# A change to a kernel

A Trainium2 kernel in raw Bass. Each change is traced through the code before it is run; then its result is given, and at the end why.

## The inputs

From the reference program:

~~~python
D_MODEL = 1024
BATCH = 1
SEQ = 256
DEPTH = 2
GRID_W = 64
CTX_LEN = 256
N_EVEN = (DEPTH + 1) // 2
N_ODD = DEPTH // 2
EPS = 1e-6
ROPE_HEAD_DIM = 64
ROPE_FREQS = ROPE_HEAD_DIM // 4
ROPE_BASE = 10000.0
SC_WIDTH = D_MODEL // 2
DA_HEADS = 4
DA_HEAD_DIM = ROPE_HEAD_DIM
DA_V_DIM = 2 * DA_HEAD_DIM
DA_QK_WIDTH = DA_HEADS * 2 * DA_HEAD_DIM
DA_WIDTH = DA_HEADS * DA_V_DIM
Q_BLOCK = 128
EVEN_SPLITS = (SC_WIDTH, 2 * SC_WIDTH, 3 * SC_WIDTH, 3 * SC_WIDTH + DA_QK_WIDTH, 3 * SC_WIDTH + 2 * DA_QK_WIDTH)
EVEN_IN = 3 * SC_WIDTH + 2 * DA_QK_WIDTH + DA_WIDTH
EVEN_OUT = SC_WIDTH + DA_WIDTH
POOL_WINDOWS = (2, 4, 8, 16)
POOL_RADII = tuple(w // 2 for w in POOL_WINDOWS)
POOL_GROUPS = 4
POOL_WIDTH = D_MODEL // 2
POOL_GROUP_DIM = POOL_WIDTH // POOL_GROUPS
RET_HEADS = 4
RET_QK_DIM = ROPE_HEAD_DIM
RET_V_DIM = 2 * RET_QK_DIM
RET_QK_WIDTH = RET_HEADS * RET_QK_DIM
RET_WIDTH = RET_HEADS * RET_V_DIM
RET_CHUNK = 128
ODD_OUT = POOL_WIDTH + RET_WIDTH
CHUNK = 64
def setup_inputs(seed=0):
    out = dict(first_inputs(seed))
    for name, value in second_inputs(seed + 1).items():
        if name != "x":
            out[name + "_2"] = value
    return out
def setup_inputs(seed=0):
    import zlib
    import numpy as np
    out = dict(_drawn_inputs(seed))
    spreads = {}
    factors = {'da_q_norm': 8.0,
     'da_k_norm': 8.0,
     'da_lq1': 8.0,
     'da_lk1': 8.0,
     'da_lq2': 8.0,
     'da_lk2': 8.0,
     'da_subln_g': 5.304,
     'pool_scale': 5.709,
     'ret_gn_g': 8.0,
     'ffn_conv_b': 8.0,
     'gdn_norm_w_2': 8.0,
     'hgrn_lb_logits_2': 8.0,
     'hgrn_norm_w_2': 8.0,
     'gla_w_gk2_2': 3.185,
     'gla_b_gk_2': 8.0,
     'gla_norm_w_2': 22.282}
    for name, (base, spread) in spreads.items():
        noise = np.random.default_rng([zlib.crc32(name.encode()), seed]).standard_normal(out[name].shape)
        drawn = base * np.exp(spread * noise) if base else spread * noise
        out[name] = __import__('jax').numpy.asarray(drawn.astype(out[name].dtype))
    for name, factor in factors.items():
        out[name] = (out[name] * factor).astype(out[name].dtype)
    return out
~~~

## The kernel

This version passes the check below. Parts that the changes do not touch are left out, as marked.

~~~python
import math
from contextlib import ExitStack, contextmanager
import numpy as np
import concourse.bass as bass
from concourse import mybir
from concourse.alu_op_type import AluOpType as ALU
F32 = mybir.dt.float32
F32R = mybir.dt.float32r
U32 = mybir.dt.uint32
ACT = mybir.ActivationFunctionType
AX_X = mybir.AxisListType.X
P = 128
D = 1024
KC = D // P
T = 256
# ... lines 16 to 22 left out
SLOTS = 4
AHEAD = SLOTS - 1
PARTS = (8, 8, 6)
BANKS = 4
# ... lines 27 to 30 left out
HG = 8
# ... lines 32 to 44 left out
class Signal:
# ... lines 46 to 52 left out
    def inc(self, by=1):
        self._of("sent")[1] += by
        return self.sem, by
    def sent(self):
        return self.sem, self._value("sent") + self.ahead
    def due(self, who, n=1):
        self._of(who)[1] += n
        return self.sem, self._value(who) + self.ahead
    def free(self, who, n=1):
        self._of(who)[1] += n
        return self.sem, self._value(who)
    def seen(self, who, back=0):
        return self.sem, self._value(who) + self.ahead - back
@contextmanager
def repeat(eng, trips, *counts):
    with eng.Fori(0, trips) as i:
        for s, who, per in counts:
            t = s._of(who)
            t[0], t[1], t[2], t[3] = t[0] + t[1], 0, i, per
        yield i
    for s, who, per in counts:
        t = s._of(who)
        assert t[1] == per, (who, t, per)
        t[0], t[1], t[2] = t[0] + per * trips, 0, None
def build(nc, a, out, stop=None):
    with ExitStack() as ctx:
# ... lines 79 to 83 left out
        def signal(name, ahead=0):
            s = Signal(ctx.enter_context(nc.semaphore(name)), ahead)
            signals.append(s)
            return s
# ... lines 88 to 90 left out
        X = sb("X", [P, KC, 2 * T])
        M = sb("M", [P, KC, T])
        R = sb("R", [P, 8, 512])
        W = sb("W", [P, 8, 512])
        VC, NV = vector_columns()
        vec = sb("vec", [P, NV])
        ident, ones, halves, swap = (sb(n, [P, P]) for n in ("ident", "ones", "halves", "swap"))
# ... lines 98 to 107 left out
        small = sb("small", [P, 160])
        eps = sb("eps", [P, 2])
        credit = sb("credit", [P, 16])
        with nc.sbuf_tensor("Pj", [P, 24, 2 * T], F32) as Pj:
# ... lines 112 to 119 left out
        P2 = Pj[:, :, :].rearrange("p c (a t) -> p (c a) t", a=2)
# ... lines 121 to 125 left out
        gb = psum("gb", [P, BANKS, 512])
        mb = psum("mb", [P, 3, 512])
        sbank = psum("sbank", [P, 512])
# ... lines 129 to 141 left out
        gemm_out = signal("gemm_out")
        gemm_taken = signal("gemm_taken", BANKS)
        dve_step = signal("dve_step")
        act_step = signal("act_step")
        stored = signal("stored")
        silu_c_ready = signal("silu_c_ready")
        mod_turned = signal("mod_turned")
        mod_ready = signal("mod_ready")
        sq_ready = signal("sq_ready")
# ... lines 151 to 156 stand in the diff
        centred = signal("centred")
        normed = signal("normed")
        affine = signal("affine")
# ... lines 160 to 166 stand in the diff
        gn_sum = signal("gn_sum")
        gn_rs = signal("gn_rs")
        gn_y = signal("gn_y")
        gn_hi = signal("gn_hi")
# ... lines 171 to 211 left out
        def _(sp):
            sp.dma_start(vec[:, :], a["vec"]).then_inc(*vec_in.inc(16))
            start = 0
            for name, n, kind in plan:
                down = name.startswith("down")
                src = a[name]
                def load(chunk, part, slot, after):
# ... lines 219 to 222 left out
                    sp.dma_start(raw[:, slot, 0:blocks, :].rearrange("p k n -> p (k n)"),
                                 of[:, part * KC * P:(part * KC + blocks) * P]).then_inc(loaded[slot].sem, 16)
# ... lines 225 to 232 left out
                if start == 0:
                    sp.dma_start(X[:, :, :], a["x"]).then_inc(*x_in.inc(16))
                with sp.Fori(0, (n - peel) // per) as i:
                    for u in range(per):
                        g, t = start + peel + u - SLOTS, peel + u
                        by, first = used(g)
# ... lines 239 to 241 left out
        def _(pool):
# ... lines 243 to 247 left out
            nc.gpsimd.memset(ones[:, :], 1.0).then_inc(*const_made.inc())
# ... lines 249 to 252 left out
            def load(t, u):
                pool.dma_start(mod_ring[u], a["mod_later"][bass.ds(t, 1)].rearrange("a p n -> p (a n)")).then_inc(mod_loaded[u].sem, 16)
# ... lines 255 to 279 left out
        def split_hi(act, slot):
# ... lines 281 to 283 left out
            act.wait_ge(*gemm_out.seen("act"))
            nc.scalar.activation(w_hi[:, slot], raw[:, slot], ACT.Identity).then_inc(*hi_ready.inc())
# ... lines 286 to 298 left out
        act_counts = ((hi_ready, "sent", BANKS), *((loaded[s], "act", 16) for s in range(SLOTS)), (gemm_out, "act", BANKS),
                      (gemm_taken, "act", BANKS))
        dve_counts = ((lo_ready, "sent", BANKS), (hi_ready, "dve", BANKS), (gemm_out, "dve", BANKS), (gemm_taken, "dve", BANKS))
        def act_tile(act, tiles=1, wait=False):
            for _ in range(tiles):
                split_hi(act, ahead["act"].next())
                here = gemm_out.due("act")
            if wait:
                act.wait_ge(*here)
        def dve_tile(dve, tiles=1):
# ... lines 309 to 320 left out
        def pe_group(pe, first, n, ready):
            for u in range(first, first + AHEAD):
                pe.wait_ge(*lo_ready.due("pe"))
                pe.wait_ge(*gemm_taken.free("pe"))
            for k in range(KC):
                ready(k)
                for u in range(first, first + AHEAD):
                    last = pe_block(gb[:, u % BANKS, 0:n], u % SLOTS, k, Xs[:, k, 0:n], Xs[:, KC + k, 0:n], k == 0, k == KC - 1)
                    if k == KC - 1:
                        last.then_inc(*gemm_out.inc())
        def pe_features(pe, tiles, n, ready=None):
            def tile(u):
                pe.wait_ge(*lo_ready.due("pe"))
                pe.wait_ge(*gemm_taken.free("pe"))
                for k in range(KC):
                    last = pe_block(gb[:, u % BANKS, 0:n], u % SLOTS, k, Xs[:, k, 0:n], Xs[:, KC + k, 0:n], k == 0, k == KC - 1)
                last.then_inc(*gemm_out.inc())
# ... lines 338 to 343 left out
                with repeat(pe, (tiles - peel) // SLOTS, (gemm_out, "sent", SLOTS), (gemm_taken, "pe", SLOTS), (lo_ready, "pe", SLOTS)):
                    for u in range(SLOTS):
                        tile(u)
        def pe_tokens(pe, tiles, n):
            with repeat(pe, tiles // SLOTS, (gemm_out, "sent", SLOTS), (gemm_taken, "pe", SLOTS), (lo_ready, "pe", SLOTS)):
                for u in range(0, SLOTS, 2):
                    pe.wait_ge(*lo_ready.due("pe", 2))
                    pe.wait_ge(*gemm_taken.free("pe", 2))
                    per = n // P // 2
                    for t in range(n // P):
                        to = gb[:, u + t // per, (t % per) * T:(t % per + 1) * T].rearrange("p (a c) -> p a c", a=2)
                        cols = slice(t * P, (t + 1) * P)
                        for k in range(KC):
                            h, l = w_hi[:, u:u + 2, k, :], w_lo[:, u:u + 2, k, :]
                            nc.tensor.matmul(to, Xs[:, k, cols], h, start=k == 0, stop=False)
# ... lines 359 to 378 stand in the diff
                pe.wait_ge(*gemm_taken.free("pe"))
# ... lines 380 to 390 stand in the diff
                    loaded[s].due("pe", 16 * runs[0] // SLOTS)
            for m in range(KC):
                pe.wait_ge(*gemm_taken.free("pe"))
                for part, blocks in enumerate(PARTS):
                    slot = (3 * m + part) % SLOTS
                    pe.wait_ge(*(lo_ready.due("pe") if split else loaded[slot].due("pe", 16)))
                    for b in range(blocks):
                        k = KC * part + b
                        if m == 0:
                            pe.wait_ge(*gemm_taken.seen("pe", 2 * FC + 1 - 2 * (k + 1)))
                        to = gb[:, m % BANKS, 0:n]
                        if split:
                            last = pe_block(to, slot, b, hid[:, 0, k, :], hid[:, 1, k, :], k == 0, k == FC - 1)
# ... lines 404 to 413 stand in the diff
            if table["now"] != name:
                nc.scalar.preload_act_table_set(name)
                table["now"] = name
        LN_EXP, SILU = "natural_log_exp_and_others", "silu_and_others"
        def act_squares(act, n, tiles):
            use_table(LN_EXP)
            for m in range(KC):
# ... lines 421 to 427 stand in the diff
            act.wait_ge(*sum_done.due("act_sum", KC))
            alink(act, nc.scalar.activation(W[:, 2, 0:n], sbank[:, 0:n], ACT.Ln, bias=eps[:, 0:1]))
            nc.scalar.activation(W[:, 3, 0:n], W[:, 2, 0:n], ACT.Exp, scale=-0.5).then_inc(*rstd_ready.inc())
            for m in range(KC):
                act.wait_ge(*normed.due("act"))
                for s in range(n // T):
                    t = normed_tile(m, n)[:, s * T:(s + 1) * T]
                    affine_of = dict(bias=modv[:, layer, 24 * norm + m, s:s + 1], scale=modA[:, layer, norm, m, s:s + 1])
                    if n == T:
                        nc.scalar.activation(Xs[:, m, 0:T], t, ACT.Identity, **affine_of)
                    last = nc.scalar.activation(t, t, ACT.Identity, **affine_of)
                last.then_inc(*affine.inc())
# ... lines 440 to 447 stand in the diff
                    dve.wait_ge(*h_ready.sent())
                nc.vector.tensor_tensor(normed_tile(m, n)[:, 0:n], X[:, m, 0:n], W[:, 3, 0:n], ALU.mult).then_inc(*normed.inc())
            norm(0)
            norm(1)
            for m in range(KC):
                if m + 2 < KC:
                    norm(m + 2)
                dve.wait_ge(*affine.due("dve"))
                if n == T:
                    nc.vector.tensor_tensor(Xs[:, KC + m, 0:T], work[:, m, :], Xs[:, m, 0:T], ALU.subtract).then_inc(*h_ready.inc())
                else:
                    dve_split(dve, normed_tile(m, n)[:, 0:n], m, n, h_ready)
        def pe_h(pe):
            def ready(k):
                pe.wait_ge(*h_ready.due("pe"))
            return ready
        def link(dve, ins):
            ins.then_inc(*dve_step.inc())
            dve.wait_ge(*dve_step.sent())
# ... lines 467 to 469 left out
        def dve_ln(dve, split=True):
            dve.wait_ge(*mean_done.due("dve"))
            nc.vector.tensor_scalar(W[:, 2, T:2 * T], mb[:, 2, 0:T], 1.0 / D, None, ALU.mult).then_inc(*mean_kept.inc())
            dve.wait_ge(*mean_kept.sent())
            def centre(m):
                nc.vector.tensor_tensor(work[:, m, :], X[:, m, 0:T], W[:, 2, T:2 * T], ALU.subtract).then_inc(*centred.inc())
            def norm(m):
                dve.wait_ge(*centred.due("dve"))
                nc.vector.tensor_tensor(work[:, m, :], work[:, m, :], W[:, 3, T:2 * T], ALU.mult).then_inc(*normed.inc())
            for m in range(3):
                centre(m)
            dve.wait_ge(*sum_done.due("dve_sum", KC))
            dve.wait_ge(*mean_squared.due("dve"))
            nc.vector.tensor_tensor(W[:, 3, 0:T], sbank[:, 0:T], W[:, 2, 0:T], ALU.subtract).then_inc(*moments.inc())
            dve.wait_ge(*rstd_ready.due("dve"))
            norm(0)
            norm(1)
            for m in range(KC):
                if m + 3 < KC:
                    centre(m + 3)
                if m + 2 < KC:
                    norm(m + 2)
                dve.wait_ge(*affine.due("dve"))
                if split:
                    nc.vector.tensor_tensor(Xs[:, KC + m, 0:T], X[:, m, 0:T], Xs[:, m, 0:T], ALU.subtract).then_inc(*h_ready.inc())
        def act_ln(act, which, i, split=True):
            mean_done.due("act")
            act.wait_ge(*mean_kept.due("act"))
            nc.scalar.activation(W[:, 2, 0:T], W[:, 2, T:2 * T], ACT.Square).then_inc(*mean_squared.inc())
            act.wait_ge(*moments.due("act"))
            alink(act, nc.scalar.activation(W[:, 3, 0:T], W[:, 3, 0:T], ACT.Ln, bias=eps[:, 1:2]))
            nc.scalar.activation(W[:, 3, T:2 * T], W[:, 3, 0:T], ACT.Exp, scale=-0.5).then_inc(*rstd_ready.inc())
            for m in range(KC):
                act.wait_ge(*normed.due("act"))
                gain = dict(bias=vcol(f"{which}_b", KC * i + m), scale=vcol(f"{which}_g", KC * i + m))
# ... lines 505 to 515 stand in the diff
                if layer is None:
                    last = nc.vector.scalar_tensor_tensor(out=X[:, m, 0:T], in0=X[:, m, 0:T], scalar=DN_ALPHA,
                                                          in1=gb[:, m % BANKS, 0:T], op0=ALU.mult, op1=ALU.add)
                else:
                    for s in range(n // T):
                        cols = slice(s * T, (s + 1) * T)
                        last = nc.vector.scalar_tensor_tensor(out=X[:, m, cols], in0=gb[:, m % BANKS, cols],
                                                              scalar=modv[:, layer, part * KC + m, s:s + 1],
                                                              in1=X[:, m, cols], op0=ALU.mult, op1=ALU.add)
# ... lines 525 to 531 stand in the diff
            def pair(i):
                for u in range(2):
                    j = i * 2 + u
                    ab, bb = gb[:, 2 * u, 0:n], gb[:, 2 * u + 1, 0:n]
                    here = gemm_out.due("dve")
                    if conv:
                        dve.wait_ge(*here)
                        at = lambda c: vec[:, bass.ds(i * 2 + (u + c), 1)] if not isinstance(i, int) else vec[:, j + c:j + c + 1]
                        tap = [at(VC["ffn_conv"] + 66 * layer + 22 * t) for t in range(3)]
                        t = W[:, 6 + u, 0:n]
                        t3, a3 = (z.rearrange("p (s t) -> p s t", t=T) for z in (t, ab))
                        link(dve, nc.vector.tensor_scalar(t, ab, tap[1], at(VC["ffn_conv_b"] + 22 * layer), ALU.mult, ALU.add))
                        link(dve, nc.vector.scalar_tensor_tensor(out=t3[:, :, 1:T], in0=a3[:, :, 0:T - 1], scalar=tap[0],
                                                                 in1=t3[:, :, 1:T], op0=ALU.mult, op1=ALU.add))
                        nc.vector.scalar_tensor_tensor(out=t3[:, :, 0:T - 1], in0=a3[:, :, 1:T], scalar=tap[2],
                                                       in1=t3[:, :, 0:T - 1], op0=ALU.mult, op1=ALU.add).then_inc(*conv_done.inc())
                    dve_tile(dve, 1 if conv else 2)
                    dve.wait_ge(*gemm_out.due("dve"))
# ... lines 550 to 561 left out
            steps = 2 * ((2 if conv else 0) + (2 if split else 0))
            last = 0 if split else 1
            with repeat(dve, FC // 2 - last, *dve_counts, (gemm_taken, "sent", 4), (silu_done, "dve", 2),
                        *(((dve_step, "sent", steps),) if steps else ()), *(((conv_done, "sent", 2),) if conv else ())) as i:
# ... lines 566 to 569 left out
        def act_ffn(act, layer, n, split=True):
            conv = layer is not None
            use_table(SILU)
            def pair():
                for u in range(2):
# ... lines 575 to 583 stand in the diff
                pair()
            ahead["act"].skip(4 * (FC // 2 - last - 1))
            if last:
                pair()
        def act_keep(act, chunks, to, src, func=ACT.Identity):
            if func == ACT.Silu:
                use_table(SILU)
            with repeat(act, chunks // BANKS, *act_counts, (gemm_taken, "sent", BANKS)) as i:
                for u in range(BANKS):
                    act_tile(act, 1, wait=True)
# ... lines 594 to 596 left out
        def act_keep_tokens(act, tiles, n, to):
            per = n // P // 2
            with repeat(act, tiles // BANKS, *act_counts, (gemm_taken, "sent", BANKS)) as i:
                for u in range(0, BANKS, 2):
                    act_tile(act, 2, wait=True)
                    gemm_taken.due("act", 2)
                    for b in range(2):
                        nc.scalar.activation(to(i * 2 + u // 2)[:, b * per:(b + 1) * per, :],
                                             gb[:, u + b, 0:per * T].rearrange("p (t n) -> p t n", n=T), ACT.Identity).then_inc(*gemm_taken.inc())
# ... lines 606 to 621 left out
        def gn_act(act, srcs, scale, ys=None, out=0, parts=1):
            use_table(LN_EXP)
            def squares(i):
                nc.scalar.activation(squares_of(i, srcs[i]), srcs[i], ACT.Square, scale=scale ** 0.5).then_inc(*gn_sq.inc())
            def root(i, n):
# ... lines 627 to 630 left out
                nc.scalar.activation(W[:, 6 + i % 2, 0:n], W[:, 6 + i % 2, 0:n], ACT.Exp, scale=-0.5).then_inc(*gn_rs.inc())
            def hi(i):
                act.wait_ge(*gn_y.due("act"))
                nc.scalar.activation(gn_rows(i, ys[i], out), ys[i], ACT.Identity).then_inc(*gn_hi.inc())
# ... lines 635 to 661 left out
        def gn_dve_out(dve, items, parts=1, out=0):
            n = 2 * T // parts
            def gated(i):
# ... lines 665 to 668 left out
                for q in range(len(gains)):
                    at = slice(q, q + 1) if len(gains) > 1 else slice(0, 2)
                    nc.vector.scalar_tensor_tensor(out=gate[:, at], in0=src[:, at], scalar=gains[q], in1=gate[:, at],
                                                   op0=ALU.mult, op1=ALU.mult).then_inc(*dve_step.inc())
            def apply(i):
                src, gains, gate = items[i]
                gn_root(dve, i, n)
                dve.wait_ge(*dve_step.sent())
# ... lines 677 to 697 left out
        def gn_out_act(act, items, scale, out=0, parts=1):
            gn_act(act, [z[0] for z in items], scale, [z[0] if z[2] is None else z[2] for z in items], out, parts)
        def rope_pe(pe, src, i, wait):
            wait()
            pe.wait_ge(*roped.free("pe"))
            nc.tensor.matmul(free_banks[i % 2][:, 0:T], swap[:, :], src[:, 0:T], start=True, stop=True).then_inc(*turned.inc())
        def rope_dve(dve, src, i):
            dve.wait_ge(*turned.due("dve"))
            dve.wait_ge(*roped.sent())
            nc.vector.tensor_tensor(W[:, 2, 0:T], src[:, 0:T], rope_cos[:, :], ALU.mult).then_inc(*dve_step.inc())
            link(dve, nc.vector.tensor_tensor(W[:, 2, T:2 * T], free_banks[i % 2][:, 0:T], rope_sin[:, :], ALU.mult))
            nc.vector.tensor_tensor(src[:, 0:T], W[:, 2, 0:T], W[:, 2, T:2 * T], ALU.add).then_inc(*roped.inc())
        mod_row = Pflat[0:2, 0:MOD_TILES * P]
        def pe_mod(pe):
            pe.wait_ge(*silu_c_ready.due("pe"))
            with repeat(pe, MOD_TILES // SLOTS, (gemm_out, "sent", SLOTS), (gemm_taken, "pe", SLOTS),
                        *((loaded[s], "pe", 16) for s in range(SLOTS))):
                for u in range(SLOTS):
                    pe.wait_ge(*loaded[u].due("pe", 16))
                    pe.wait_ge(*gemm_taken.free("pe"))
                    for k in range(KC):
                        last = nc.tensor.matmul(gb[0:2, u, 0:P], silu_c[:, k, :], raw[:, u, k, :], start=k == 0, stop=k == KC - 1)
                    last.then_inc(*gemm_out.inc())
            pe.wait_ge(*consts_rest.due("pe", 16 * len(FIRST_CONSTS)))
            pe.wait_ge(*gemm_taken.seen("pe"))
# ... lines 723 to 725 left out
        def act_mod(act):
            use_table(SILU)
            act.wait_ge(*vec_in.due("act", 16))
            nc.scalar.activation(silu_c[:, :, :].rearrange("p k s -> p (k s)"), vcol("c", 0, 16), ACT.Silu).then_inc(*silu_c_ready.inc())
# ... lines 730 to 732 left out
            with repeat(act, MOD_TILES // BANKS, (gemm_out, "act", BANKS), (gemm_taken, "act", BANKS), (gemm_taken, "sent", BANKS)) as i:
                for u in range(BANKS):
                    act.wait_ge(*gemm_out.due("act"))
                    gemm_taken.due("act")
                    nc.scalar.activation(row[:, bass.ds(i * BANKS + u, 1), :], gb[0:2, u, 0:P], ACT.Identity).then_inc(*gemm_taken.inc())
            act.wait_ge(*c_rows_in.due("act", 16))
            nc.scalar.activation(M[:, :, :], M[:, :, :], ACT.Silu).then_inc(*c_rows_ready.inc())
        def mod_scale(layer, norm):
            g = vcol(f"norm{norm + 1}_g", KC * layer, KC).unsqueeze(2).broadcast_to([P, KC, 2])
            scale = modv[:, layer, 8 * (3 * norm + 1):8 * (3 * norm + 2), :]
# ... lines 743 to 751 left out
        def dve_mod_tile(dve, layer, chunk, u):
            dve.wait_ge(*mod_loaded[u].due("dve", 16))
            at = slice(chunk, chunk + 1) if isinstance(chunk, int) else bass.ds(chunk, 1)
            sums = small[:, 80 + 2 * u:82 + 2 * u]
            product = W[:, 2:4, :].rearrange("p c t -> p (c t)")
            for s in range(2):
                last = nc.vector.tensor_tensor_reduce(mod_ring[u] if s else product, mod_ring[u], c_rows[:, s, :], 1.0, 0.0, ALU.mult, ALU.add,
                                                      sums[:, s:s + 1])
                link(dve, last)
            b = vec[:, VC["mod_b"] + 48 * layer:VC["mod_b"] + 48 * layer + 48]
            nc.vector.tensor_tensor(modv[:, layer, at, :], sums.unsqueeze(1), b[:, at].unsqueeze(2).broadcast_to([P, 1, 2]),
                                    ALU.add).then_inc(*mod_used.inc())
# ... lines 764 to 775 left out
        def pe_even(pe):
            pe.wait_ge(*lam_prod.due("pe"))
            nc.tensor.matmul(mb[:, 2, 0:2], ones[0:64, :], small[0:64, 0:2], start=True, stop=True).then_inc(*lam_sum.inc())
# ... lines 779 to 811 left out
            def ready(k):
# ... lines 813 to 845 left out
        def dve_even(dve):
# ... lines 847 to 861 left out
            for c in range(4):
# ... lines 863 to 865 left out
                tap = [vcol("sc_conv", 4 * t + c) for t in range(3)]
# ... lines 867 to 904 left out
        def pe_odd(pe):
# ... lines 906 to 959 left out
            def ready(k):
# ... lines 961 to 965 left out
        def act_odd(act):
            alink(act, nc.scalar.activation(small[:, 48:56], vcol("decay", 0, 8), ACT.Exp))
            nc.scalar.activation(lg, small[:, 48:56], ACT.Identity, scale=-1.0).then_inc(*act_step.inc())
            for i in range(4):
                n = T if i < 2 else 2 * T
                act_tile(act, 1, wait=True)
                gemm_taken.due("act")
                nc.scalar.activation(Pj[:, i, 0:n], gb[:, i, 0:n], ACT.Identity).then_inc(*gemm_taken.inc())
# ... lines 974 to 976 left out
            for i in range(4):
                act_tile(act, 1, wait=True)
                gemm_taken.due("act")
                nc.scalar.activation(Pj[:, 10 + i, 0:T], gb[:, i, 0:T], ACT.Silu).then_inc(*gemm_taken.inc())
            nc.scalar.activation(small[:, 158:159], eps[:, 0:1], ACT.Identity).then_inc(*kept.inc())
            act.wait_ge(*pe_a.due("act"))
            nc.scalar.activation(pooled, gb[:, 0:2, :].rearrange("p c (g t) -> p (c g) t", g=2), ACT.Identity).then_inc(*act_a.inc())
# ... lines 984 to 990 left out
            for h in range(HR):
# ... lines 992 to 994 left out
                nc.scalar.activation(wb, bwd, ACT.Exp, scale=lg[:, 4 + h:5 + h]).then_inc(*decay_exp.inc())
            decay_used.due("act")
            for h in range(HR):
                act.wait_ge(*head_out.due("act"))
                nc.scalar.activation(M[:, 4 + h, :], mb[:, h % 2, 0:T], ACT.Identity).then_inc(*head_kept.inc())
# ... lines 1000 to 1002 left out
        def dve_odd(dve):
# ... lines 1004 to 1009 left out
            for h in range(HR):
                dve.wait_ge(*decay_exp.due("dve"))
                for z, mask in ((wf, fwd_mask), (wb, bwd_mask)):
                    nc.vector.tensor_tensor(z[:, 0, :], z[:, 0, :], mask, ALU.mult).then_inc(*dve_step.inc())
                dve.wait_ge(*dve_step.sent())
                nc.vector.tensor_tensor(Pj[:, 14 + 2 * h:16 + 2 * h, :], wf, wb, ALU.add).then_inc(*decay_used.inc())
# ... lines 1016 to 1051 left out
        def pe_gdn(pe, i, ready):
# ... lines 1053 to 1063 left out
            pe.wait_ge(*gemm_taken.seen("pe"))
# ... lines 1065 to 1148 left out
            for g in range(4):
                if g % 2 == 0:
                    pe.wait_ge(*act_a.due("pe"))
                bank = gb[:, 2 + g, :] if g < 2 else mb[:, g - 2, :]
# ... lines 1153 to 1158 left out
            gn_pe(pe, HG // 2, ones)
            pe_out(pe, T, lambda k: None if k % 2 else pe.wait_ge(*gn_applied.due("pe")), layer_norm=True)
        inv_base = {"pe": 0}
        def head_items(mixer):
            gain = {"gdn0": vcol("gdn_norm", 0), "gdn1": vcol("gdn_norm", 1), "hgrn": vcol("hgrn_norm")}[mixer]
# ... lines 1164 to 1176 stand in the diff
            alink(act, nc.scalar.activation(small[:, 158:159], eps[:, 0:1], ACT.Identity))
            use_table(LN_EXP)
            act.wait_ge(*pe_a.due("act"))
            act.wait_ge(*dve_a.due("act"))
            alink(act, nc.scalar.activation(ln_t, soft, ACT.Exp, scale=-1.0))
            alink(act, nc.scalar.activation(ln_t, ln_t, ACT.Ln, bias=ones[:, 0:1]))
            nc.scalar.activation(e_small[:, 0, :], vcol("a_log", 8 * i, 8), ACT.Exp)
            nc.scalar.activation(beta, sbank[:, 0:32].rearrange("p (a c) -> p a c", a=2)[:, :, 0:8], ACT.Exp, scale=-1.0).then_inc(*act_a.inc())
# ... lines 1185 to 1187 left out
            nc.scalar.activation(y_small[:, 1, :], sbank[:, 72:80], ACT.Exp)
            nc.scalar.activation(G_tok, sbank[:, 64:80].rearrange("p (a c) -> p a c", a=2), ACT.Identity).then_inc(*act_a.inc())
# ... lines 1190 to 1193 left out
            for h in range(HG):
                act.wait_ge(*pe_a.due("act"))
                if h == 0:
                    act.wait_ge(*mixed.due("act", HG))
# ... lines 1198 to 1200 left out
            for n in range(4 * LEVELS):
                act.wait_ge(*inv_y.due("act"))
                nc.scalar.activation(prod[n % 2], gb[:, n % 2, :], ACT.Identity).then_inc(*inv_y_kept.inc())
            for c, to, bank in ((0, v_new[0], gb), (1, state, mb), (2, v_new[1], gb)):
                for g in range(2):
                    act.wait_ge(*pe_a.due("act"))
                    nc.scalar.activation(to[:, 4 * g:4 * g + 4, :], bank[:, g, :].rearrange("p (h t) -> p h t", h=4), ACT.Identity).then_inc(*act_a.inc())
            for g in range(4):
                act.wait_ge(*pe_a.due("act"))
                bank = gb[:, 2 + g, :] if g < 2 else mb[:, g - 2, :]
                nc.scalar.activation(M[:, 2 * g:2 * g + 2, :], bank.rearrange("p (h t) -> p h t", h=2), ACT.Identity).then_inc(*act_step.inc())
            act.wait_ge(*act_step.sent())
# ... lines 1213 to 1227 stand in the diff
                    nc.vector.scalar_tensor_tensor(out=t[:, 3:T], in0=a[:, 0:T - 3], scalar=tap[0], in1=t[:, 3:T],
                                                   op0=ALU.mult, op1=ALU.add).then_inc(*gemm_taken.inc())
                    nc.vector.memset(small[:, 150 + u:151 + u], 0.0).then_inc(*conv_done.inc())
                    dve_tile(dve)
                dve_tile(dve)
                gemm_out.due("dve")
# ... lines 1234 to 1236 left out
            ba = sbank[:, 0:32].rearrange("p (a c) -> p a c", a=2)
            dt = vcol("dt_bias", 8 * i, 8).unsqueeze(1).broadcast_to([P, 2, 8])
            link(dve, nc.vector.tensor_tensor(y_small, ba[:, :, 8:16], dt, ALU.add))
# ... lines 1240 to 1242 left out
            nc.vector.scalar_tensor_tensor(out=g_tok, in0=soft, scalar=-1.0, in1=e_small[:, 0:1, :].broadcast_to([P, 2, 8]),
                                           op0=ALU.mult, op1=ALU.mult).then_inc(*dve_step.inc())
# ... lines 1245 to 1254 left out
            nc.vector.tensor_tensor(beta_g, beta[:, 1, :], y_small[:, 1, :], ALU.mult).then_inc(*dve_step.inc())
            nc.vector.tensor_tensor(q_dec, q_dec, P2[:, 0:HG, P:T], ALU.mult).then_inc(*dve_step.inc())
# ... lines 1257 to 1279 left out
            for l in range(LEVELS):
                for g in range(4):
# ... lines 1282 to 1289 left out
                    nc.vector.copy_predicated(pair(inv_T), mask[0], mb[:, g % 2, :].rearrange("p (j t) -> p j t", j=4)).then_inc(*inv_done.inc())
# ... lines 1291 to 1294 left out
            nc.vector.memset(small[:, 154:155], 0.0).then_inc(*dve_a.inc())
# ... lines 1296 to 1321 left out
        def pe_gla_core(pe, z):
# ... lines 1323 to 1355 left out
            pe_out(pe, T, lambda k: None if k % 2 else pe.wait_ge(*gn_applied.due("pe")), layer_norm=True)
        def act_gla_core(act, z):
            n = z.heads * T
            act.wait_ge(*pe_a.due("act"))
            nc.scalar.activation(z.G, gbf[:, 0:n], ACT.Identity, scale=1.0 / 16 if z.name == "gla" else 1.0).then_inc(*act_a.inc())
# ... lines 1361 to 1363 left out
            for c in range(4):
                act.wait_ge(*pe_a.due("act"))
                nc.scalar.activation(M[:, 2 * c:2 * c + 2, :], gb[:, c, :].rearrange("p (a t) -> p a t", a=2), ACT.Identity).then_inc(*act_step.inc())
# ... lines 1367 to 1370 left out
        def dve_gla_core(dve, z):
            n, scale = z.heads * T, P ** -0.5
# ... lines 1373 to 1380 left out
            nc.vector.memset(Hflat[:, 0:4096], 0.0).then_inc(*dve_step.inc())
            nc.vector.memset(Rflat[:, 0:z.heads * 384], 0.0).then_inc(*dve_step.inc())
            differences(0)
            dve.wait_ge(*dve_step.sent())
# ... lines 1385 to 1411 left out
        def pe_hgrn(pe, ready):
# ... lines 1413 to 1416 left out
            pe.wait_ge(*gemm_taken.seen("pe"))
# ... lines 1418 to 1426 left out
        def act_hgrn(act):
            z = hgrn_
            act.wait_ge(*dve_a.due("act"))
            nc.scalar.activation(small[:, 0:32], small[:, 0:32], ACT.Exp).then_inc(*act_a.inc())
            for c in range(KC):
                act_tile(act, 1, wait=True)
                gemm_taken.due("act")
                nc.scalar.activation(z.k[:, c, :], gb[:, c % BANKS, 0:T], ACT.Exp, scale=-1.0).then_inc(*gemm_taken.inc())
# ... lines 1435 to 1441 left out
            nc.scalar.activation(z.lf.rearrange("p t n -> p (t n)"), gbf, ACT.Identity).then_inc(*act_a.inc())
            act_gla_core(act, z)
        def dve_hgrn(dve):
# ... lines 1445 to 1462 left out
            dve.wait_ge(*gemm_taken.seen("dve"))
# ... lines 1464 to 1467 left out
            for h in range(HG):
                nc.vector.tensor_scalar(e[:, h, :], z.k[:, h, :], small[:, 56 + h:57 + h], small[:, 48 + h:49 + h], ALU.mult, ALU.add).then_inc(*dve_step.inc())
            dve.wait_ge(*dve_step.sent())
# ... lines 1471 to 1478 left out
        def pe_gla(pe, ready):
# ... lines 1480 to 1492 left out
            pe.wait_ge(*gemm_taken.seen("pe"))
            pe_gla_core(pe, z)
        def act_gla(act):
# ... lines 1496 to 1499 left out
            nc.scalar.activation(gk_T[0:16, :], sbank[0:16, 0:T], ACT.Identity).then_inc(*act_a.inc())
# ... lines 1501 to 1506 left out
            nc.scalar.activation(z.lf, z.lf, ACT.Ln, bias=ones[:, 0:1]).then_inc(*act_a.inc())
# ... lines 1508 to 1526 left out
        def _(pe):
            pe.wait_ge(*const_made.due("pe", 3))
            pe_mod(pe)
            for m in range(KC):
                pe_sum(pe, m, 2 * T)
            if "ev_in" in names:
                pe_even(pe)
            if "up0" in names:
                pe_ffn(pe, 2 * T, False, 2 * T, warm=12)
            if "od_in" in names:
                pe_odd(pe)
            if "up1" in names:
                pe_ffn(pe, T, True, 0)
            for i, mixer in second:
# ... lines 1541 to 1547 stand in the diff
            act.wait_ge(*const_made.due("act", 3))
            act_begin(act)
            use_table(LN_EXP)
            act.wait_ge(*x_in.due("act", 16))
            for m in range(KC):
                act.wait_ge(*sum_done.free("act"))
                nc.scalar.activation(W[:, m % 2, :], X[:, m, :], ACT.Square, scale=1 / 32).then_inc(*sq_ready.inc())
            act.wait_ge(*mod_ready.due("act"))
            act_rms(act, 0, 0, 2 * T)
            if "ev_in" in names:
                act_even(act)
                act_squares(act, 2 * T, 1)
                act.wait_ge(*mod_ready.due("act"))
                act_rms(act, 0, 1, 2 * T)
            if "up0" in names:
                act_ffn(act, 0, 2 * T, split=False)
# ... lines 1564 to 1568 left out
                act_rms(act, 1, 0, 2 * T)
# ... lines 1570 to 1587 left out
            if stop is None:
# ... lines 1589 to 1592 left out
        def _(dve):
            dve.wait_ge(*vec_in.due("dve", 16))
            dve.wait_ge(*x_in.due("dve", 16))
            dve.wait_ge(*consts_rest.due("dve", 16 * len(FIRST_CONSTS)))
            nc.vector.tensor_tensor(small[0:64, 0:2], vec[0:64, VC["lam"]:VC["lam"] + 4:2], vec[0:64, VC["lam"] + 1:VC["lam"] + 4:2],
# ... lines 1598 to 1607 stand in the diff
                dve_ffn(dve, 0, 2 * T, split=False)
# ... lines 1609 to 1621 stand in the diff
                dve_residual(dve, 1, 5, T, 3)
                dve.wait_ge(*gemm_taken.seen("dve"))
                for m in range(KC):
                    dve_split(dve, X[:, m, 0:T], m, T, h_ready)
# ... lines 1626 to 1636 stand in the diff
    halves = ((i[:, None] // 64) == (i[None, :] // 64)).astype(np.float32)
    swap = np.zeros((P, P), np.float32)
    for d in range(P):
        if d % 32 < 16:
# ... lines 1641 to 1647 left out
    tri = np.concatenate([(i[:, None] <= i[None, :]), np.ones((P, P), bool)], 1).astype(np.float32)
# ... lines 1649 to 1672 left out
def lay_out(v):
# ... lines 1674 to 1710 left out
    vec = {
# ... lines 1712 to 1717 left out
        "gdn_conv": np.concatenate([taps(v["gdn_conv_w_2"][i]) for i in range(2)], 1),
# ... lines 1719 to 1738 left out
~~~

## The check

Each version is built for the chip and then run in the instruction-level simulator with its race detector on. The run must end, and the outputs must be finite and agree with the reference within bounds. A version can fail by a data race, a semaphore race, a deadlock, NaN or inf, wrong values, a read of memory that it has not written, or a refusal by the build. The simulator fills memory that was never written with NaN and refuses most reads of bytes that still belong to an earlier tile. The race detector takes semaphore waits and drains, with what follows from them, as order. Queue order serves between TensorE's matmuls and transposes, except in the row-tile case below; on another engine it does not order a compute instruction's write after an earlier compute instruction's read, whatever the distance. It also counts as data races, when nothing orders them, two engines on one PSUM bank and 32-partition quadrant, reads included; two matmuls from different row tiles of one tiling mode into one bank and quadrant; and two Pool instructions in which different Q7 cores both read or both write the same 16 partitions, the cores being counted from each operand's start partition. A wait on an engine's compute instruction covers its earlier compute instructions. Most reads of SBUF or PSUM bytes last written under another tensor's name are refused, padding included.

## Change 1, to the kernel above

~~~diff
--- before.py
+++ after.py
@@ -151,6 +151,8 @@
         sum_done = signal("sum_done", 2)
         rstd_ready = signal("rstd_ready")
         moments = signal("moments")
+        x_added = signal("x_added")
+        sums_kept = signal("sums_kept")
         mean_done = signal("mean_done")
         mean_kept = signal("mean_kept")
         mean_squared = signal("mean_squared")
@@ -160,7 +162,7 @@
         h_ready = signal("h_ready")
         conv_done = signal("conv_done")
         silu_done = signal("silu_done")
-        conv_kept = signal("conv_kept", 3)
+        tap_done = signal("tap_done")
         kept = signal("kept")
         gn_src = signal("gn_src")
         gn_sq = signal("gn_sq")
@@ -359,20 +361,28 @@
                             nc.tensor.matmul(to, Xs[:, KC + k, cols], h, start=False, stop=False)
                             last = nc.tensor.matmul(to, Xs[:, k, cols], l, start=False, stop=k == KC - 1)
                     last.then_inc(*gemm_out.inc(2))
+        x_sum = W[:, 4, 0:T]
+        def sq_sum(n):
+            return W[:, 5, 0:n]
+        def squares_at(m, n):
+            return W[:, m % 2, 0:n]
         def pe_sum(pe, m, n):
             pe.wait_ge(*sq_ready.due("pe"))
             nc.tensor.matmul(sbank[:, 0:n], ones[:, :], W[:, m % 2, 0:n], start=m == 0, stop=m == KC - 1).then_inc(*sum_done.inc())
-        def pe_stats(pe, m, n, layer_norm, since):
+        def pe_stats(pe, n, layer_norm):
+            pe.wait_ge(*sums_kept.due("pe"))
             if layer_norm:
-                pe.wait_ge(*gemm_taken.seen("pe", since))
-                mean = nc.tensor.matmul(mb[:, 2, 0:T], ones[:, :], X[:, m, 0:T], start=m == 0, stop=m == KC - 1)
-                if m == KC - 1:
-                    mean.then_inc(*mean_done.inc())
-            pe_sum(pe, m, n)
+                nc.tensor.matmul(mb[:, 2, 0:T], ones[:, :], x_sum, start=True, stop=False)
+            nc.tensor.matmul(sbank[:, 0:n], ones[:, :], sq_sum(n), start=True, stop=False)
+            if layer_norm:
+                pe.wait_ge(*gemm_taken.seen("pe"))
+                nc.tensor.matmul(mb[:, 2, 0:T], ones[:, :], X[:, KC - 1, 0:T], start=False, stop=True).then_inc(*mean_done.inc())
+            pe.wait_ge(*sq_ready.due("pe", KC))
+            nc.tensor.matmul(sbank[:, 0:n], ones[:, :], squares_at(KC - 1, n), start=False, stop=True).then_inc(*sum_done.inc())
         def pe_warm(pe, n):
             for _ in range(n):
                 nc.tensor.matmul(mb[:, 0, :], ones[:, :], vec[:, 0:512], start=True, stop=True)
-        def pe_out(pe, n, ready, layer_norm=False, warm=6):
+        def pe_out(pe, n, ready, layer_norm=False, warm=5):
             pe_group(pe, 0, n, ready)
             for m in range(AHEAD, KC):
                 pe.wait_ge(*lo_ready.due("pe"))
@@ -380,11 +390,9 @@
                 for k in range(KC):
                     last = pe_block(gb[:, m % BANKS, 0:n], m % SLOTS, k, Xs[:, k, 0:n], Xs[:, KC + k, 0:n], k == 0, k == KC - 1)
                 last.then_inc(*gemm_out.inc())
-                for done in {4: (0, 1), 5: (2, 3), 6: (4, 5), 7: (6,)}.get(m, ()):
-                    pe_stats(pe, done, n, layer_norm, m - done)
-            pe_stats(pe, KC - 1, n, layer_norm, 0)
+            pe_stats(pe, n, layer_norm)
             pe_warm(pe, warm)
-        def pe_ffn(pe, n, split, stats, layer_norm=False, warm=6):
+        def pe_ffn(pe, n, split, stats, layer_norm=False, warm=5):
             pe_features(pe, 2 * FC, n, pe_h(pe))
             if not split:
                 for s in range(SLOTS):
@@ -404,10 +412,8 @@
                         else:
                             last = nc.tensor.matmul(to, raw[:, slot, b, :], Pj[:, k, 0:n], start=k == 0, stop=k == FC - 1)
                     last.then_inc(*gemm_out.inc())
-                if m and stats:
-                    pe_stats(pe, m - 1, stats, layer_norm, 1)
             if stats:
-                pe_stats(pe, KC - 1, stats, layer_norm, 0)
+                pe_stats(pe, stats, layer_norm)
                 pe_warm(pe, warm)
         table = {"now": None}
         def use_table(name):
@@ -421,7 +427,7 @@
                 act_tile(act, tiles) if tiles > 0 else gemm_out.due("act", -tiles)
                 act.wait_ge(*gemm_taken.due("act"))
                 act.wait_ge(*sum_done.free("act"))
-                nc.scalar.activation(W[:, m % 2, 0:n], X[:, m, 0:n], ACT.Square, scale=1 / 32).then_inc(*sq_ready.inc())
+                nc.scalar.activation(squares_at(m, n) if m else sq_sum(n), X[:, m, 0:n], ACT.Square, scale=1 / 32).then_inc(*sq_ready.inc())
         def normed_tile(m, n):
             return W[:, 4 + m % 4, :] if n > T else work[:, m, :]
         def act_rms(act, layer, norm, n):
@@ -440,8 +446,10 @@
         def dve_split(dve, src, k, n, sig):
             link(dve, nc.vector.tensor_copy(Xs[:, k, 0:n], src))
             nc.vector.tensor_tensor(Xs[:, KC + k, 0:n], src, Xs[:, k, 0:n], ALU.subtract).then_inc(*sig.inc())
-        def dve_rms(dve, n):
+        def dve_rms(dve, n, first=False):
             sum_done.due("dve_sum", KC)
+            if first:
+                sq_ready.due("dve", KC)
             dve.wait_ge(*rstd_ready.due("dve"))
             def norm(m):
                 if m >= 4 and n > T:
@@ -505,11 +513,29 @@
                 if split:
                     nc.scalar.activation(Xs[:, m, 0:T], work[:, m, :], ACT.Identity, **gain)
                 nc.scalar.activation(X[:, m, 0:T], work[:, m, :], ACT.Identity, **gain).then_inc(*affine.inc())
-        def dve_residual(dve, layer, part, n, tiles, beside=None):
+        def dve_sums(dve, m, n, layer_norm):
+            sq_ready.due("dve")
+            if m == 0 or m == KC - 1:
+                return
+            dve.wait_ge(*gemm_taken.sent())
+            if layer_norm:
+                if m > 1:
+                    dve.wait_ge(*x_added.sent())
+                nc.vector.tensor_tensor(x_sum, X[:, 0, 0:T] if m == 1 else x_sum, X[:, m, 0:T], ALU.add).then_inc(*x_added.inc())
+            if m > 1:
+                dve.wait_ge(*sum_done.sent())
+            dve.wait_ge(*sq_ready.seen("dve"))
+            nc.vector.tensor_tensor(sq_sum(n), sq_sum(n), squares_at(m, n), ALU.add).then_inc(*sum_done.inc(2 if m == 1 else 1))
+            if m == KC - 2:
+                dve.wait_ge(*sum_done.sent())
+                if layer_norm:
+                    dve.wait_ge(*x_added.sent())
+                nc.vector.memset(small[:, 156:157], 0.0).then_inc(*sums_kept.inc())
+        def dve_residual(dve, layer, part, n, tiles, beside=None, stats=0):
             for m in range(KC):
                 if beside:
                     beside(m)
-                if tiles > 0:
+                if tiles > 0 and (tiles > 1 or m == 0):
                     dve_tile(dve, max(tiles - 1, 1))
                 dve.wait_ge(*gemm_out.due("dve", abs(tiles)))
                 gemm_taken.due("dve")
@@ -525,7 +551,9 @@
                         if s + 1 < n // T:
                             last.then_inc(*dve_step.inc())
                 last.then_inc(*gemm_taken.inc())
-                if tiles > 1:
+                if stats:
+                    dve_sums(dve, m, stats, layer is None)
+                if tiles > 1 or tiles == 1 and m < KC - 1:
                     dve_tile(dve)
         def dve_ffn(dve, layer, n, split=True):
             conv = layer is not None
@@ -575,9 +603,12 @@
                     act_tile(act, 1, wait=not conv)
                     if conv:
                         act.wait_ge(*conv_done.due("act"))
+                    else:
+                        act_tile(act, 1)
                     src = W[:, 6 + u, 0:n] if conv else gb[:, 2 * u, 0:n]
                     nc.scalar.activation(W[:, 4 + u, 0:n], src, ACT.Silu).then_inc(*silu_done.inc())
-                    act_tile(act, 1)
+                    if conv:
+                        act_tile(act, 1)
                     gemm_taken.due("act", 2)
             last = 0 if split else 1
             with repeat(act, FC // 2 - last, *act_counts, (silu_done, "sent", 2), *(((conv_done, "act", 2),) if conv else ())):
@@ -1164,13 +1195,19 @@
             return [(M[:, h:h + 2, :], [gain], P2[:, 24 + h:26 + h, :]) for h in range(0, HG, 2)]
         def act_gdn(act, i):
             use_table(SILU)
-            with repeat(act, HG, *act_counts, (conv_kept, "sent", 3), (conv_done, "act", 3), (gemm_taken, "sent", 1)) as r:
+            with repeat(act, HG, *act_counts, (tap_done, "sent", 3), (conv_done, "act", 3), (gemm_taken, "sent", 1)) as r:
+                def silu(u):
+                    act.wait_ge(*conv_done.due("act"))
+                    nc.scalar.activation(P2[:, bass.ds(r * 3 + u, 1), :], W[:, 4 + u, 0:T], ACT.Silu)
                 for u in range(3):
-                    act_tile(act)
+                    act_tile(act, 1, wait=True)
                     gemm_taken.due("act")
-                    act.wait_ge(*conv_done.due("act"))
-                    nc.scalar.activation(P2[:, bass.ds(r * 3 + u, 1), :], W[:, 4 + u, 0:T], ACT.Silu).then_inc(*conv_kept.inc())
+                    tap = vec[:, bass.ds(r * 3 + (u + VC["gdn_conv"] + 96 * i + 72), 1)]
+                    nc.scalar.activation(W[:, 4 + u, 0:T], gb[:, u, 0:T], ACT.Identity, scale=tap).then_inc(*tap_done.inc())
+                    if u:
+                        silu(u - 1)
                 act_tile(act, 1, wait=True)
+                silu(2)
                 gemm_taken.due("act")
                 nc.scalar.activation(P2[:, bass.ds(r + 3 * HG, 1), :], gb[:, 3, 0:T], ACT.Silu).then_inc(*gemm_taken.inc())
             ahead["act"].skip(28)
@@ -1213,15 +1250,14 @@
             gn_out_act(act, head_items(f"gdn{i}"), 1.0 / P)
             dve_a.due("act", 13)
         def dve_gdn(dve, i):
-            with repeat(dve, HG, *dve_counts, (conv_done, "sent", 3), (gemm_taken, "sent", 3), (conv_kept, "dve", 3),
-                        (dve_step, "sent", 9)) as r:
+            with repeat(dve, HG, *dve_counts, (conv_done, "sent", 3), (gemm_taken, "sent", 3), (tap_done, "dve", 3),
+                        (dve_step, "sent", 6)) as r:
                 for u in range(3):
                     a, t = gb[:, u, 0:T], W[:, 4 + u, 0:T]
                     tap = [vec[:, bass.ds(r * 3 + (u + VC["gdn_conv"] + 96 * i + 24 * k), 1)] for k in range(4)]
-                    dve.wait_ge(*gemm_out.due("dve"))
+                    gemm_out.due("dve")
                     gemm_taken.due("dve")
-                    dve.wait_ge(*conv_kept.free("dve"))
-                    link(dve, nc.vector.tensor_scalar(t, a, tap[3], None, ALU.mult))
+                    dve.wait_ge(*tap_done.due("dve"))
                     for k in (2, 1):
                         link(dve, nc.vector.scalar_tensor_tensor(out=t[:, 3 - k:T], in0=a[:, 0:T - 3 + k], scalar=tap[k], in1=t[:, 3 - k:T],
                                                                  op0=ALU.mult, op1=ALU.add))
@@ -1541,7 +1577,7 @@
                 if f"{mixer}_in" in names:
                     {"hgrn": pe_hgrn, "gla": pe_gla}.get(mixer, lambda e, r: pe_gdn(e, i // 3, r))(pe, pe_h(pe))
                 if f"up_2_{i}" in names:
-                    pe_ffn(pe, T, True, T, layer_norm=True, warm=6 if i < 3 else 0)
+                    pe_ffn(pe, T, True, T, layer_norm=True, warm=5 if i < 3 else 0)
         @block.scalar
         def _(act):
             act_mod(act)
@@ -1598,10 +1634,10 @@
                                     ALU.mult).then_inc(*lam_prod.inc())
             dve_mod(dve)
             dve_begin(dve)
-            dve_rms(dve, 2 * T)
+            dve_rms(dve, 2 * T, first=True)
             if "ev_in" in names:
                 dve_even(dve)
-                dve_residual(dve, 0, 2, 2 * T, 1, lambda m: dve_mod_tile(dve, 0, 40 + m, m % 4))
+                dve_residual(dve, 0, 2, 2 * T, 1, lambda m: dve_mod_tile(dve, 0, 40 + m, m % 4), stats=2 * T)
                 dve_mod_done(dve, 0, ())
                 dve_rms(dve, 2 * T)
             if "up0" in names:
@@ -1609,13 +1645,13 @@
                 def beside(m):
                     for t in range(6 * m, 6 * m + 6):
                         dve_mod_tile(dve, 1, t, t % 4)
-                dve_residual(dve, 0, 5, 2 * T, -3, beside)
+                dve_residual(dve, 0, 5, 2 * T, -3, beside, stats=2 * T)
                 dve_mod_done(dve, 1, (0, 1))
                 dve_begin(dve)
                 dve_rms(dve, 2 * T)
             if "od_in" in names:
                 dve_odd(dve)
-                dve_residual(dve, 1, 2, T, 1)
+                dve_residual(dve, 1, 2, T, 1, stats=T)
                 dve_rms(dve, T)
             if "up1" in names:
                 dve_ffn(dve, 1, T)
@@ -1626,11 +1662,11 @@
             for i, mixer in second:
                 if f"{mixer}_in" in names:
                     {"hgrn": dve_hgrn, "gla": dve_gla}.get(mixer, lambda e: dve_gdn(e, i // 3))(dve)
-                    dve_residual(dve, None, 0, T, 1)
+                    dve_residual(dve, None, 0, T, 1, stats=T)
                     dve_ln(dve)
                 if f"up_2_{i}" in names:
                     dve_ffn(dve, None, T)
-                    dve_residual(dve, None, 0, T, 3)
+                    dve_residual(dve, None, 0, T, 3, stats=T)
                     dve_ln(dve, split=i < 3)
 def shape_tables():
     i = np.arange(P)
~~~

### Trace

1. Hunks in order.
 - Signals: `x_added` and `sums_kept` are added. `conv_kept` (ahead 3) becomes `tap_done` (ahead 0).
 - Statistics: `x_sum` is W[:,4,0:T], `sq_sum` is W[:,5,0:n], `squares_at` is W[:,m%2]. `pe_stats` now runs once per residual, on mb bank 2 and sbank; `pe_out` and `pe_ffn` drop the per-m calls; warm goes from 6 to 5.
 - `act_squares`: m=0 writes `sq_sum`.
 - `dve_rms`: new `first` argument, which counts `sq_ready` for DVE.
 - `dve_sums` is new. It uses `sq_ready`, `gemm_taken`, `x_added`, `sum_done`, `sums_kept` and small column 156.
 - `dve_residual`: takes `stats`; the tile order for `tiles == 1` moves.
 - `act_ffn`: the second `act_tile` moves before Silu when there is no conv.
 - `act_gdn`/`dve_gdn`: the first tap moves to ScalarE, and `dve_step` per trip goes from 9 to 6.
 - Call sites: `stats=` and `first=True`.

2. Signal arithmetic. `due` returns value + ahead, and `free` returns value alone, so a semaphore with ahead=2 stands at 2 before any increment. `inc` does `self._of("sent")[1] += by`, and `sent` reads `self._value("sent") + self.ahead`. The key "sent" carries no engine name.

3. Squares buffers. Does Act overwrite a square before DVE adds it? `sum_done.free("act")` for m asks for m+1, that is m-1 real increments in this group. DVE gives 2 at m=1 (`inc(2 if m == 1 else 1)`), then 1 for each of m=2..6, and PE gives the eighth.
 - m=2 writes W0, its first use in the group.
 - m=3 writes W1 and needs 2, which arrive after DVE's m=1 add read W1.
 - m=4 writes W0 and needs 3, after the m=2 add.
 - m=7 writes W1 and needs 6, after the m=5 add.
 The group total is 7 + 1 = 8 = KC, matching `sum_done.due("act_sum", KC)`. This reuse closes by those waits.

4. PE statistics. Are `x_sum` and `sq_sum` complete when the matmuls read them? `sums_kept` is incremented by a memset issued after waits on `sum_done` and `x_added`. X[:, 7] follows `gemm_taken.seen("pe")`, and W1 for m=7 follows `sq_ready.due("pe", KC)`. Each bank sees a start=True matmul and then a stop=True one, with no other group between them in that bank. The accumulation closes.

5. `dve_sums` waits. Which increments does `dve.wait_ge(*gemm_taken.sent())` count? `gemm_taken` is incremented by ScalarE (`act_mod`, `act_keep`, `act_keep_tokens`, `act_odd`, `act_hgrn`, `act_gdn`) and by DVE (`dve_residual`, `dve_ffn`, `dve_gdn`). Both go through `inc` into the one "sent" record. The engine functions appear in the order sync, gpsimd, tensor, scalar, vector, and each is a whole program. When the vector function is emitted, "sent" already holds ScalarE's increments for the entire kernel, including `act_odd`, `act_gdn` and `act_hgrn`, which come after the even layer.

6. The first place it bites. The first residual with stats is `dve_residual(dve, 0, 2, 2 * T, 1, ..., stats=2 * T)`. At m=0 `dve_sums` returns. At m=1 DVE waits for 4 + all ScalarE increments of the kernel + DVE's own so far. `act_odd` alone contributes at least 8 that lie behind this point: its two printed loops of four. ScalarE must first pass `act_rms(act, 0, 1, 2 * T)`, which waits on `sum_done.due("act_sum", KC)`. Those eight include seven from the DVE adds standing behind the wait. The target therefore cannot be reached: DVE waits on later ScalarE work, which waits on DVE.

7. Is `sum_done.sent()` sound, taken separately? PE traces `pe_sum` eight times at the start and `pe_stats` once per residual with statistics. Taking only the even, up0 and odd ones, the record holds 8 + 3 = 11 before any vector increment. After m=1's `inc(2)` it holds 13, so the wait at m=2 asks for at least 13 + 2 = 15. The semaphore then really holds 2 + 8 + 2 = 12. The missing PE increments come after `sums_kept`, which DVE has yet to send. This is a second cycle of the same kind. By contrast `sq_ready.seen("dve")` counts per consumer and is right, since `first=True` supplies the opening eight.

8. Could the left-out lines of Signal change this? `_of` and `_value` are unseen, but they receive only the string "sent", and neither `inc` nor `sent` is given an engine. The printed uses of `sent()` in the earlier code are on signals with one producer in the printed lines: `dve_step`, `act_step`, `h_ready`, `roped`, `mean_kept`. The new `x_added` is also single-producer and closes.

9. `act_ffn` and `dve_residual` tile order. For `tiles == 1`, one `dve_tile` runs at m=0 before the wait, then one after each of m=0..6, which totals 8 as before. Without conv, `act_tile(act, 1)` before Silu still gives two tiles per u. The counts agree.

10. `act_gdn`/`dve_gdn` counts. `link` runs for k in (2, 1) over three u, which is 6, as declared; `tap_done` gets 3. Activation with a per-partition scale from vec is a legal operand, since the Trainium skill says scale may be a [128,1] pointer. Is the next trip's write to W[:,5] ordered after `silu(1)` reads it on the same engine? `silu(1)` follows `tap_done` for u=2. The printed waits up to the next trip's u=1 tap are gemm_out for tiles 3, 4, 5 and conv_done(2). Tile 5's hi was issued before `silu(1)`, so none of these evidently follows that read. Left-out lines in `split_hi` may add a wait. A write-after-read race on W5 is thus possible, but only in a gdn mixer, well after step 6.

11. Forecast. The hang in step 6 is met on every schedule in the even layer's residual, before any gdn trip. Step 7 would stop the same function one m later. The possible race of step 10 ranks below. The run should stop with DVE held at `gemm_taken.sent()`, PE at `sums_kept` and ScalarE at `sum_done`: a deadlock.

Verdict before the run: it deadlocks (chance of passing: 9 in 100).

### Result

The version deadlocked.

~~~text
DeadlockException: Deadlock detected!
simulate(): machine quiescent with 5 timeline(s) still parked — deadlock:
  Core 0: DVE waits for ACT, ACT waits for DVE.
  The program has branches, so an instruction said to be still to come may never run.
  Core 0: DVE is stuck at I-15879 (EventSemaphore, just before kernel.py:528): gemm_taken (Sem119) is 46 and must be >= 134. ACT I-12807 (Activation, kernel.py:1004) would add 1, but comes 110 instructions after I-12623, where ACT is stuck; 163 more instructions would add to it.
  Core 0: ACT is stuck at I-12623 (EventSemaphore, just before kernel.py:430): gemm_taken (Sem119) is 46 and must be >= 47. DVE I-15891 (TensorScalarPtr, kernel.py:548) would add 1, but comes 9 instructions after I-15879, where DVE is stuck; 163 more instructions would add to it.
  Core 0: PL is stuck at I-19777 (FusedRegOps, just before kernel.py:256): mod_used (Sem111) is 26 and must be >= 27. DVE I-15888 (TensorTensor, kernel.py:793) would add 1, but comes 7 instructions after I-15879, where DVE is stuck; 53 more instructions would add to it.
  Core 0: SP is stuck at I-19631 (FusedRegOps, just before kernel.py:225): lo_ready (Sem117) is 29 and must be >= 30. DVE I-15882 (TensorTensor, kernel.py:292) would add 1, but comes 2 instructions after I-15879, where DVE is stuck; 218 more instructions would add to it.
  ... the rest is left out
~~~

## Trying a fix

Steps 5 and 6 hold: `gemm_taken` stands at 46, DVE demands 134, and ACT needs 47 from DVE. Step 7's `sum_done.sent()` waits repeat the slip. Waits need counts confined to the current residual. Step 10's W5 reuse also needs a completion wait, which `conv_kept` can supply.

~~~diff
--- before.py
+++ after.py
@@ -164,4 +164,5 @@
         silu_done = signal("silu_done")
         tap_done = signal("tap_done")
+        conv_kept = signal("conv_kept", 3)
         kept = signal("kept")
         gn_src = signal("gn_src")
@@ -518,5 +519,5 @@
             if m == 0 or m == KC - 1:
                 return
-            dve.wait_ge(*gemm_taken.sent())
+            dve.wait_ge(*gemm_taken.seen("dve"))
             if layer_norm:
                 if m > 1:
@@ -524,9 +525,9 @@
                 nc.vector.tensor_tensor(x_sum, X[:, 0, 0:T] if m == 1 else x_sum, X[:, m, 0:T], ALU.add).then_inc(*x_added.inc())
             if m > 1:
-                dve.wait_ge(*sum_done.sent())
+                dve.wait_ge(*sum_done.seen("dve_sum", -m))
             dve.wait_ge(*sq_ready.seen("dve"))
             nc.vector.tensor_tensor(sq_sum(n), sq_sum(n), squares_at(m, n), ALU.add).then_inc(*sum_done.inc(2 if m == 1 else 1))
             if m == KC - 2:
-                dve.wait_ge(*sum_done.sent())
+                dve.wait_ge(*sum_done.seen("dve_sum", -(m + 1)))
                 if layer_norm:
                     dve.wait_ge(*x_added.sent())
@@ -1196,12 +1197,14 @@
         def act_gdn(act, i):
             use_table(SILU)
-            with repeat(act, HG, *act_counts, (tap_done, "sent", 3), (conv_done, "act", 3), (gemm_taken, "sent", 1)) as r:
+            with repeat(act, HG, *act_counts, (tap_done, "sent", 3), (conv_done, "act", 3), (gemm_taken, "sent", 1),
+                        (conv_kept, "sent", 3), (conv_kept, "act", 3)) as r:
                 def silu(u):
                     act.wait_ge(*conv_done.due("act"))
-                    nc.scalar.activation(P2[:, bass.ds(r * 3 + u, 1), :], W[:, 4 + u, 0:T], ACT.Silu)
+                    nc.scalar.activation(P2[:, bass.ds(r * 3 + u, 1), :], W[:, 4 + u, 0:T], ACT.Silu).then_inc(*conv_kept.inc())
                 for u in range(3):
                     act_tile(act, 1, wait=True)
                     gemm_taken.due("act")
                     tap = vec[:, bass.ds(r * 3 + (u + VC["gdn_conv"] + 96 * i + 72), 1)]
+                    act.wait_ge(*conv_kept.free("act"))
                     nc.scalar.activation(W[:, 4 + u, 0:T], gb[:, u, 0:T], ACT.Identity, scale=tap).then_inc(*tap_done.inc())
                     if u:
~~~

`seen("dve")` includes the residual's current `gemm_taken` increment. `dve_sum` holds eight per finished group, so adding m, or seven at the end, names DVE's earlier sums exactly. `conv_kept` orders each W slot's next tap after its Silu three increments back. Left-out `gemm_taken` bookkeeping, W4 or W5 users and column 156 remain risks, as does a second race in the moved statistics. On balance a pass is somewhat likelier than not. Chance of passing: 69 in 100.

The patched version passed the check.

The run confirms that the patched version ends without a reported race and within bounds; it was not run on a chip. The two kinds of count cure the cycle and leave the sums on DVE, so the change keeps its purpose. `conv_kept` went in untested by itself. It waits more often than step 10 asks: in the printed lines the reuse of W4 and W6 was already ordered by `conv_done` waits, so there the new wait is redundant and only the one for W5 adds order.

## Why change 1 failed

`inc` adds to one "sent" record whichever engine calls it, and each engine's block is emitted whole. So `sent()` gives the count up to the wait only where the waiting engine is the one producer. Where another engine also increments, a wait for the increments due so far needs another count, such as the waiter's own record of what is due. The rule comes from the code and the message.

Before the change DVE had no such wait: PE made the sums and, under `layer_norm`, waited with `gemm_taken.seen("pe", since)`. A chip would hang too: the Trainium skill's page on debugging hangs lists unsatisfiable semaphore waits as a cause.

The trace in hindsight. The forecast was right; steps 5 and 6 decided it.

Step 11's "ScalarE at `sum_done`" is false: the message has it at `gemm_taken`, inside `act_squares`. It had not reached the wait in `act_rms` that step 6 used to close the cycle.

Step 11's "PE at `sums_kept`" is likely false too: DVE still owes six of the residual's eight `dve_tile` calls, at most three of them look-ahead, so PE lacks tiles inside `pe_out`. PE's line is left out of the message.

Step 7's 15 against 12 recounts; that wait was never reached, and the patched version replaces it. Step 10's W[:,5] doubt was never tested: the patched version orders that reuse with `conv_kept`, and no run tried it without. Step 8 rested on unseen `_of` and `_value`, which the 134 bears out.

To carry over. When a wait is built from a running "sent" count, check that the waiting engine alone increments that signal. Where blocks are emitted whole, a producer emitted before the waiter has already put its later increments into the count, and a producer emitted after it has put in none.
